# A change to a kernel

A Trainium2 kernel in Tile. Each change is traced through the code before it is run; then its result is given, and at the end why.

## The inputs

From the reference program:

~~~python
D_MODEL = 4096
BATCH = 1
SEQ = 256
DEPTH = 1
MIX_WIDTH = D_MODEL
NSA_WIDTH = D_MODEL // 2
GM_WIDTH = D_MODEL // 4
MEM_WIDTH = D_MODEL // 4
DH = 128
N_HEADS_NSA = NSA_WIDTH // DH
HEADS_PER_GROUP = 4
N_KV = N_HEADS_NSA // HEADS_PER_GROUP
KV_WIDTH = N_KV * DH
N_BRANCH = 3
CMP_LEN = 32
CMP_STRIDE = 16
SLC_BLOCK = 64
SLC_RATIO = SLC_BLOCK // CMP_STRIDE
TOP_N = 16
WINDOW = 512
Q_BLOCK = 128
CHUNK = 128
GM_GROUPS = 4
GM_DG = GM_WIDTH // GM_GROUPS
MEM_LEN = 256
MEM_HEADS = 4
MEM_DH = MEM_WIDTH // MEM_HEADS
LN_EPS = 1e-5
SPLIT_SIZES = (NSA_WIDTH,
               KV_WIDTH, KV_WIDTH,
               KV_WIDTH, KV_WIDTH,
               KV_WIDTH, KV_WIDTH,
               N_HEADS_NSA * N_BRANCH,
               NSA_WIDTH,
               GM_WIDTH, GM_WIDTH, GM_WIDTH,
               MEM_WIDTH, MEM_WIDTH)
IN_WIDTH = 2 * NSA_WIDTH + 6 * KV_WIDTH + N_HEADS_NSA * N_BRANCH + 3 * GM_WIDTH + 2 * MEM_WIDTH
_first_inputs = setup_inputs
~~~

The reference program's inputs, by name, type and shape:

~~~text
x: float32 [1, 256, 4096]
mem: float32 [1, 256, 4096]
w_in: float32 [4096, 12336]
w_cmp_k1: float32 [4096, 128]
w_cmp_k2: float32 [128, 128]
w_cmp_v1: float32 [4096, 128]
w_cmp_v2: float32 [128, 128]
pe_cmp_k: float32 [32, 128]
pe_cmp_v: float32 [32, 128]
gm_ln_g: float32 [1024]
gm_ln_b: float32 [1024]
w_spatial: float32 [4, 128, 128]
b_spatial: float32 [4, 128]
w_mem_kv: float32 [4096, 2048]
w_out: float32 [4096, 4096]
ln_g: float32 [4096]
ln_b: float32 [4096]
~~~

## The kernel

This version passes the check below.

~~~python
import heapq
from contextlib import ExitStack
import concourse.bass as bass
import concourse.tile as tile
from concourse import mybir
from concourse.masks import make_identity
from concourse._compat import with_exitstack
F32 = mybir.dt.float32
F32R = mybir.dt.float32r
AF = mybir.ActivationFunctionType
OP = mybir.AluOpType
AX = mybir.AxisListType
P = 128
D_MODEL = 4096
SEQ = 256
NT = SEQ // P
KT = D_MODEL // P
DH = 128
HEADS = 16
HG = 4
KV = 4
N_CMP = 15
CMP_STRIDE = 16
CMP_LEN = 32
GM_GROUPS = 4
LN_EPS = 1e-5
ALPHA = 2.0 ** 0.25
SCALE = DH ** -0.5
MSCALE = 256 ** -0.5
FAR = 1e30
GELU_C = 0.7978845608028654
GELU_A = 0.044715
O_Q, O_KC, O_VC, O_KS, O_VS, O_KW, O_VW, O_GATE = 0, 2048, 2560, 3072, 3584, 4096, 4608, 5120
O_ZN, O_U, O_V, O_ZG, O_QM, O_ZM = 5168, 7216, 8240, 9264, 10288, 11312
def slope(h):
    return 2.0 ** (-8.0 * (h + 1) / HEADS)
def bcast_rows(ap, n):
    return bass.AP(tensor=ap.tensor, offset=ap.offset, ap=[[0, P], [1, n]])
@with_exitstack
def decoder_layer(ctx: ExitStack, tc: tile.TileContext, x, mem, w_in, w_cmp_k1, w_cmp_k2, w_cmp_v1,
                  w_cmp_v2, pe_cmp_k, pe_cmp_v, gm_ln_g, gm_ln_b, w_spatial, b_spatial, w_mem_kv,
                  w_out, ln_g, ln_b, out):
    nc = tc.nc
    x2, mem2, out2 = x[0], mem[0], out[0]
    const = ctx.enter_context(tc.tile_pool(name="const", bufs=1))
    pages = ctx.enter_context(tc.tile_pool(name="pages", bufs=18))
    wp = ctx.enter_context(tc.tile_pool(name="wp", bufs=3))
    work = ctx.enter_context(tc.tile_pool(name="work", bufs=2))
    psum = ctx.enter_context(tc.tile_pool(name="psum", bufs=4, space=bass.MemoryType.PSUM))
    ctx.enter_context(tc.manual_schedule())
    def page(dtype, name):
        return pages.tile([P, 2048], dtype, name=name, tag="pg")
    def side_bank(name):
        return psum.tile([P, 512], F32, name=name, tag="sd", bufs=4)
    queue, seq, now = [], [0], [0]
    def later(fn, delay=1, cost=0.0):
        seq[0] += 1
        heapq.heappush(queue, (now[0] + delay, seq[0], cost, fn))
    def chain(items):
        items = [it if len(it) == 3 else (1,) + it for it in items]
        def go(i):
            items[i][2]()
            if i + 1 < len(items):
                later(lambda: go(i + 1), *items[i + 1][:2])
        later(lambda: go(0), *items[0][:2])
    BUDGET = 1.1
    def run_side():
        spent, kept = 0.0, []
        while queue and queue[0][0] <= now[0]:
            ready, s, cost, fn = heapq.heappop(queue)
            if cost and spent and spent + cost > BUDGET:
                kept.append((ready, s, cost, fn))
                continue
            spent += cost
            fn()
        for k in kept:
            heapq.heappush(queue, k)
    ident = const.tile([P, P], F32, name="ident")
    make_identity(nc, ident)
    eps = const.tile([P, 1], F32, name="eps")
    nc.gpsimd.memset(eps, LN_EPS)
    dist = const.tile([P, SEQ], F32, name="dist")
    nc.gpsimd.iota(dist, pattern=[[-1, SEQ]], base=P, channel_multiplier=1,
                   allow_small_or_imprecise_dtypes=True)
    nc.gpsimd.affine_select(dist, dist, pattern=[[-1, SEQ]], base=P, channel_multiplier=1,
                            compare_op=OP.is_ge, fill=FAR)
    distc = const.tile([P, NT, N_CMP], F32, name="distc")
    nc.gpsimd.iota(distc, pattern=[[P, NT], [-CMP_STRIDE, N_CMP]], base=1 - CMP_LEN,
                   channel_multiplier=1, allow_small_or_imprecise_dtypes=True)
    nc.gpsimd.affine_select(distc, distc, pattern=[[P, NT], [-CMP_STRIDE, N_CMP]], base=1 - CMP_LEN,
                            channel_multiplier=1, compare_op=OP.is_ge, fill=FAR)
    maskc = const.tile([P, NT, N_CMP], F32, name="maskc")
    nc.gpsimd.memset(maskc, 1.0)
    nc.gpsimd.affine_select(maskc, maskc, pattern=[[P, NT], [-CMP_STRIDE, N_CMP]], base=1 - CMP_LEN,
                            channel_multiplier=1, compare_op=OP.is_ge, fill=0.0)
    alibic = const.tile([P, NT, HEADS, N_CMP], F32, name="alibic")
    def build_alibic():
        for h in range(HEADS):
            nc.vector.tensor_scalar_mul(alibic[:, :, h, :], distc, -slope(h))
    fst = const.tile([P, NT, 8, 6], F32, name="fst")
    lnc = const.tile([P, NT, 35], F32R, name="lnc")
    mv = const.tile([P, NT, 5], F32, name="mv")
    nc.gpsimd.memset(lnc.bitcast(F32), 0.0)
    nc.gpsimd.memset(lnc[:, :, 2:35:32].bitcast(F32), 1.0)
    gates = const.tile([P, NT, HEADS * 3], F32, name="gates")
    kcT = const.tile([P, KV, N_CMP], F32, name="kcT")
    vcn = const.tile([N_CMP, KV, DH], F32, name="vcn")
    wsT = const.tile([P, GM_GROUPS, P], F32, name="wsT")
    bT = const.tile([P, GM_GROUPS], F32, name="bT")
    peT = const.tile([P, 2, CMP_LEN], F32, name="peT")
    w2 = const.tile([P, 2, DH], F32, name="w2")
    def load_small():
        pe = work.tile([P, 2, 512], F32, name="pe", tag="nat")
        ws = work.tile([P, 2, 512], F32, name="ws", tag="nat")
        wsv = ws[:, 0, :].rearrange("p (g s) -> p g s", g=GM_GROUPS)
        for k, (dst, src) in enumerate((
                (w2[:, 0, :], w_cmp_k2), (w2[:, 1, :], w_cmp_v2), (pe[:CMP_LEN, 0, :DH], pe_cmp_k),
                (pe[:CMP_LEN, 1, :DH], pe_cmp_v), (pe[:GM_GROUPS, 0, DH:2 * DH], b_spatial),
                (wsv, w_spatial.rearrange("g t s -> t g s")))):
            later(lambda dst=dst, src=src: nc.sync.dma_start(dst, src), k + 1)
        later(lambda: nc.gpsimd.affine_select(wsv, wsv, pattern=[[0, GM_GROUPS], [-1, P]], base=0,
                                              channel_multiplier=1, compare_op=OP.is_ge, fill=0.0), 8)
        def t1():
            ps = side_bank("ps_small")
            nc.tensor.transpose(ps[:, 0:CMP_LEN], pe[:CMP_LEN, 0, :DH], ident[:CMP_LEN, :CMP_LEN])
            nc.tensor.transpose(ps[:, 32:32 + CMP_LEN], pe[:CMP_LEN, 1, :DH], ident[:CMP_LEN, :CMP_LEN])
            nc.tensor.transpose(ps[:, 64:64 + GM_GROUPS], pe[:GM_GROUPS, 0, DH:2 * DH],
                                ident[:GM_GROUPS, :GM_GROUPS])
            later(lambda: (nc.vector.tensor_copy(peT.rearrange("p a l -> p (a l)"), ps[:, 0:64]),
                           nc.vector.tensor_copy(bT, ps[:, 64:64 + GM_GROUPS])))
        def t2():
            ps = side_bank("ps_ws")
            for g in range(GM_GROUPS):
                nc.tensor.transpose(ps[:, g * P:(g + 1) * P], wsv[:, g, :], ident)
            later(lambda: nc.scalar.activation(wsT.rearrange("p g t -> p (g t)"), ps, AF.Copy))
        later(t1, 9, 0.3)
        later(t2, 11, 0.5)
    def split_from(src, hi, lo):
        nc.scalar.activation(hi, src, AF.Copy)
        nc.vector.tensor_tensor(lo, src, hi.bitcast(F32), op=OP.subtract)
    def load_rows(src, kg, name, pieces=1):
        t = work.tile([P, NT, 512], F32, name=name, tag="nat")
        v = src[:, kg * 512:(kg + 1) * 512].rearrange("(t p) d -> p t d", p=P)
        for q in range(pieces):
            c = slice(q * 512 // pieces, (q + 1) * 512 // pieces)
            nc.sync.dma_start(t[:, :, c], v[:, :, c])
        return t
    def transposed_group(nat, pg, name, steps_between, after=lambda i: None):
        pv = pg.rearrange("p (b s t) -> p b s t", b=4, s=2)
        def half(i):
            ps = side_bank(name)
            for b in range(2):
                for t in range(NT):
                    c = (2 * i + b) * P
                    nc.tensor.transpose(ps[:, b * SEQ + t * P:b * SEQ + (t + 1) * P],
                                        nat[:, t, c:c + P], ident)
            pb = ps.rearrange("p (b t) -> p b t", b=2)
            def evac():
                split_from(pb, pv[:, 2 * i:2 * i + 2, 0, :], pv[:, 2 * i:2 * i + 2, 1, :])
            if steps_between:
                later(evac)
            else:
                evac()
        if steps_between:
            chain([(0.45, lambda: half(0)), (0.45, lambda: half(1))])
        else:
            for i in range(2):
                half(i)
                after(i)
    class Chunk:
        def __init__(self, w, col, width, ops, order, done, name):
            self.w, self.col, self.width, self.ops = w, col, width, ops
            self.order, self.done, self.name = order, done, name
            self.acc = None
    chunks = []
    memp = [None] * 8
    xp = [None] * 8
    yp = {}
    def x_op(kt, part, t, src):
        return src[kt // 4][:, ((kt % 4) * 2 + part) * SEQ + t * P:((kt % 4) * 2 + part) * SEQ + (t + 1) * P]
    natural = list(range(KT))
    def add(w, col, width, src, done, name, order=natural):
        chunks.append(Chunk(w, col, width, src, order, done, name))
    def to_nat(c, fn=None, name="nat"):
        t = work.tile([P, NT, 512], F32, name=name, tag="nat")
        for i in range(NT):
            if fn:
                fn(t[:, i, :], c.acc[i], i)
            else:
                nc.scalar.activation(t[:, i, :c.width], c.acc[i][:, :c.width], AF.Copy)
        return t
    def nat_to_T(nat, evac, name):
        def half(i):
            ps = side_bank(name)
            for b in range(2):
                for t in range(NT):
                    c = (2 * i + b) * P
                    nc.tensor.transpose(ps[:, b * SEQ + t * P:b * SEQ + (t + 1) * P], nat[:, t, c:c + P], ident)
            later(lambda: evac(i, ps))
        chain([(0.45, lambda: half(0)), (0.45, lambda: half(1))])
    kmT = [None]
    vm = [None]
    def done_km(j):
        def f(c):
            nat = to_nat(c)
            if j == 0:
                kmT[0] = page(F32, "kmT")
            kv = kmT[0].rearrange("p (b t) -> p b t", b=8)
            nat_to_T(nat, lambda i, ps: nc.vector.tensor_copy(
                kv[:, 4 * j + 2 * i:4 * j + 2 * i + 2, :], ps.rearrange("p (b t) -> p b t", b=2)), "ps_km")
        return f
    def done_vm(j):
        def f(c):
            if j == 0:
                vm[0] = page(F32, "vm")
            v = vm[0].rearrange("p (t n) -> p t n", t=NT)
            for i in range(NT):
                nc.scalar.activation(v[:, i, j * 512:(j + 1) * 512], c.acc[i], AF.Copy)
        return f
    def silu_nat(c, name):
        t = work.tile([P, NT, 512], F32, name=name, tag="nat")
        for i in range(NT):
            nc.scalar.activation(t[:, i, :], c.acc[i], AF.Sigmoid)
            nc.vector.tensor_tensor(t[:, i, :], c.acc[i], t[:, i, :], op=OP.mult)
        return t
    def half_T(dst, name):
        def evac(i, ps):
            nc.scalar.activation(dst[:, 2 * i:2 * i + 2, :].rearrange("p b t -> p (b t)"), ps, AF.Copy)
        return evac
    zmT, qmT = [None] * 2, [None] * 2
    def done_zm(j):
        def f(c):
            if j == 0:
                zmT[0] = page(F32, "zmT").rearrange("p (j b t) -> p j b t", j=2, b=4)
            nat_to_T(silu_nat(c, "zm"), half_T(zmT[0][:, j], "zm"), "ps_zm")
        return f
    def y_page(first, name):
        pg = page(F32R, name)
        yp[first // 4] = pg
        return pg.rearrange("p (b s t) -> p b s t", b=4, s=2)
    def gated(ps, z, dst, lo_dst, name):
        y = work.tile([P, 512], F32, name=name, tag="y")
        nc.vector.tensor_tensor(y.rearrange("p (b t) -> p b t", b=z.shape[1]), ps, z, op=OP.mult)
        yv = y.rearrange("p (b t) -> p b t", b=z.shape[1])
        later(lambda: split_from(yv, dst, lo_dst))
    def done_qm(j):
        def f(c):
            if j == 0:
                qmT[0] = page(F32, "qmT").rearrange("p (j b t) -> p j b t", j=2, b=4)
            def scaled(o, a, i):
                nc.scalar.activation(o, a, AF.Copy, scale=MSCALE)
            nat_to_T(to_nat(c, scaled, "qm"), half_T(qmT[0][:, j], "qm"), "ps_qm")
            later(lambda: mem_attention(j), 4, 0.0)
        return f
    def mem_attention(j):
        kv = kmT[0].rearrange("p (b t) -> p b t", b=8)
        vv = vm[0].rearrange("p (t n) -> p t n", t=NT)
        yv = y_page(24 + 4 * j, f"y_mem{j}")
        prob, pT, ops = {}, {}, []
        def scores(t):
            ps = side_bank("ps_ms")
            for hh in range(2):
                for b in range(2):
                    blk = 2 * hh + b
                    nc.tensor.matmul(ps[:, hh * SEQ:(hh + 1) * SEQ], qmT[0][:, j, blk, t * P:(t + 1) * P],
                                     kv[:, 4 * j + blk, :], start=(b == 0), stop=(b == 1))
            def soft():
                nm = work.tile([P, 8], F32, name="nm", tag="st", bufs=6)
                nc.vector.tensor_reduce(nm[:, 0:2], ps.rearrange("p (h m) -> p h m", h=2), axis=AX.X,
                                        op=OP.max, negate=True)
                pr = work.tile([P, 512], F32, name="pm", tag="sm", bufs=6)
                prob[t] = pr
                def exps():
                    for hh in range(2):
                        nc.scalar.activation(pr[:, hh * SEQ:(hh + 1) * SEQ], ps[:, hh * SEQ:(hh + 1) * SEQ], AF.Exp,
                                             bias=nm[:, hh:hh + 1], accum_out=nm[:, 2 + hh:3 + hh])
                def norm():
                    nc.vector.reciprocal(nm[:, 4:6], nm[:, 2:4])
                    for hh in range(2):
                        nc.vector.tensor_scalar_mul(pr[:, hh * SEQ:(hh + 1) * SEQ],
                                                    pr[:, hh * SEQ:(hh + 1) * SEQ], nm[:, 4 + hh:5 + hh])
                later(exps)
                later(norm, 2)
            later(soft)
        def trans(hh):
            ps = side_bank("ps_mt")
            for m in range(2):
                for t in range(NT):
                    nc.tensor.transpose(ps[:, m * SEQ + t * P:m * SEQ + (t + 1) * P],
                                        prob[t][:, hh * SEQ + m * P:hh * SEQ + (m + 1) * P], ident)
            pt = work.tile([P, 512], F32, name="pTm", tag="pT", bufs=3)
            pT[hh] = pt
            later(lambda: nc.scalar.activation(pt, ps, AF.Copy))
        def pv(hh):
            ps = side_bank("ps_mo")
            for b in range(2):
                for m in range(2):
                    n = ((2 * j + hh) * 2 + b) * P
                    nc.tensor.matmul(ps[:, b * SEQ:(b + 1) * SEQ], vv[:, m, n:n + P],
                                     pT[hh][:, m * SEQ:(m + 1) * SEQ], start=(m == 0), stop=(m == 1))
            later(lambda: gated(ps.rearrange("p (b t) -> p b t", b=2), zmT[0][:, j, 2 * hh:2 * hh + 2, :],
                                yv[:, 2 * hh:2 * hh + 2, 0, :], yv[:, 2 * hh:2 * hh + 2, 1, :], "ym"))
        chain([(1.7, lambda: scores(0)), (1.7, lambda: scores(1)), (0, lambda: None), (0, lambda: None),
               (0, lambda: None),
               (0.45, lambda: trans(0)), (0.45, lambda: trans(1)), (1.7, lambda: pv(0)), (1.7, lambda: pv(1))])
    def done_cmp(which):
        def f(c):
            nat = to_nat(c)
            pg = page(F32, f"blk{which}").rearrange("p (a g t) -> p a g t", a=2, g=KV)
            def evac(i, ps):
                for a in range(2):
                    pe = peT[:, which, a * CMP_STRIDE:(a + 1) * CMP_STRIDE]
                    nc.vector.tensor_tensor(
                        pg[:, a, 2 * i:2 * i + 2, :].rearrange("p g (j l) -> p (g j) l", l=CMP_STRIDE),
                        ps.rearrange("p (j l) -> p j l", l=CMP_STRIDE),
                        pe[:, None, :].to_broadcast([P, 32, CMP_STRIDE]), op=OP.add)
            nat_to_T(nat, evac, "ps_c")
            later(lambda: compress(which, pg), 4)
        return f
    def compress(which, pg):
        w1d = (w_cmp_k1, w_cmp_v1)[which]
        acc = [None]
        w1 = {}
        def load(i):
            w1[i] = page(F32, "w1").rearrange("p (l h) -> p l h", h=P)
            nc.sync.dma_start(w1[i], w1d[i * 2048:(i + 1) * 2048, :].rearrange("(l p) h -> p l h", p=P))
        def mm(i):
            if i == 0:
                acc[0] = side_bank("ps_h")
            for l in range(8 * i, 8 * i + 8):
                a, r = divmod(l, CMP_STRIDE)
                blk = pg[:, a].rearrange("p g (j l) -> p g j l", l=CMP_STRIDE)[:, :, a:a + N_CMP, r]
                nc.tensor.matmul(acc[0][:, :KV * N_CMP].rearrange("p (g j) -> p g j", g=KV), w1[i // 2][:, l % 16, :],
                                 blk, start=(l == 0), stop=(l == CMP_LEN - 1))
        n = KV * N_CMP
        t = work.tile([P, 6, n], F32, name="gelu", tag="gelu", bufs=1)
        def gelu():
            nc.scalar.activation(t[:, 0, :], acc[0][:, :n], AF.Copy)
            nc.vector.tensor_tensor(t[:, 1, :], t[:, 0, :], t[:, 0, :], op=OP.mult)
            nc.vector.tensor_tensor(t[:, 2, :], t[:, 1, :], t[:, 0, :], op=OP.mult)
            nc.vector.scalar_tensor_tensor(t[:, 3, :], t[:, 2, :], GELU_A, t[:, 0, :], op0=OP.mult, op1=OP.add)
            nc.scalar.activation(t[:, 4, :], t[:, 3, :], AF.Tanh, scale=GELU_C)
        def gelu2():
            nc.vector.tensor_scalar(t[:, 1, :], t[:, 4, :], 1.0, 0.5, op0=OP.add, op1=OP.mult)
            nc.vector.tensor_tensor(t[:, 5, :], t[:, 1, :], t[:, 0, :], op=OP.mult)
        def second():
            ps = side_bank("ps_c2")
            if which == 0:
                nc.tensor.matmul(ps[:, :n], w2[:, 0, :], t[:, 5, :], start=True, stop=True)
                later(lambda: nc.vector.tensor_copy(kcT.rearrange("p g j -> p (g j)"), ps[:, :n]))
            else:
                for g in range(KV):
                    nc.tensor.matmul(ps[:N_CMP, g * DH:(g + 1) * DH], t[:, 5, g * N_CMP:(g + 1) * N_CMP],
                                     w2[:, 1, :], start=True, stop=True)
                later(lambda: nc.vector.tensor_copy(vcn.rearrange("p g d -> p (g d)"), ps[:N_CMP, :]))
        load(0)
        load(1)
        chain([(0, lambda: None), (0.8, lambda: mm(0)), (0.8, lambda: mm(1)), (0.8, lambda: mm(2)),
               (0.8, lambda: mm(3)), (0, gelu), (0, lambda: None), (0, gelu2), (0.4, second)])
    kswT, vsw = [None], [None]
    def done_k(br):
        def f(c):
            if br == 0:
                kswT[0] = page(F32, "kswT").rearrange("p (g r t) -> p g r t", g=KV, r=2)
            nat = to_nat(c)
            def evac(i, ps):
                nc.scalar.activation(kswT[0][:, 2 * i:2 * i + 2, br, :], ps.rearrange("p (g t) -> p g t", g=2),
                                     AF.Copy)
            nat_to_T(nat, evac, "ps_k")
        return f
    def done_v(br, lo, hi, src=0):
        def f(c):
            if vsw[0] is None:
                vsw[0] = page(F32, "vsw").rearrange("p (r t n) -> p r t n", r=2, t=NT)
            for i in range(NT):
                nc.scalar.activation(vsw[0][:, br, i, lo:hi], c.acc[i][:, src:src + hi - lo], AF.Copy)
        return f
    def done_vg(c):
        done_v(1, 280, 512)(c)
        for i in range(NT):
            nc.scalar.activation(gates[:, i, :], c.acc[i][:, 232:280], AF.Sigmoid)
    zq = {}
    def done_zn(g):
        def f(c):
            zq[g] = page(F32, f"zq{g}").rearrange("p (a h t) -> p a h t", a=2, h=HG)
            nat_to_T(silu_nat(c, "zn"), half_T(zq[g][:, 0], "zn"), "ps_zn")
        return f
    def done_q(g):
        def f(c):
            def scaled(o, a, i):
                nc.scalar.activation(o, a, AF.Copy, scale=SCALE)
            nat_to_T(to_nat(c, scaled, "q"), half_T(zq[g][:, 1], "q"), "ps_q")
            later(lambda: nsa(g), 4)
        return f
    def nsa(g):
        yv = y_page(4 * g, f"y_nsa{g}")
        zT, qT = zq[g][:, 0], zq[g][:, 1]
        a, b = (nsa_block(g, t, yv, zT, qT) for t in range(NT))
        items = [a["cmp"], b["cmp"]] + a["scores"] + b["scores"][:2] + a["norm"] + b["scores"][2:]
        items += a["out"] + b["norm"] + b["out"]
        chain(items)
    def nsa_block(g, t, yv, zT, qT):
        nk = (t + 1) * P
        d = dist[:, SEQ - nk:]
        hu = 2 - t
        s = work.tile([P, 64], F32, name="coef", tag="coef", bufs=4)
        pc = work.tile([P, HG, 16], F32, name="pc", tag="pc", bufs=4)
        pcv = pc[:, :, :N_CMP]
        probs, pT, o = {}, {}, [None]
        def cmp_scores():
            ps = side_bank("ps_sc")
            for h in range(HG):
                nc.tensor.matmul(ps[:, h * N_CMP:(h + 1) * N_CMP], qT[:, h, t * P:(t + 1) * P], kcT[:, g, :],
                                 start=True, stop=True)
            def soft():
                nc.vector.tensor_tensor(pcv, ps[:, :HG * N_CMP].rearrange("p (h j) -> p h j", h=HG),
                                        alibic[:, t, 4 * g:4 * g + 4, :], op=OP.add)
                nc.vector.tensor_reduce(s[:, 48:52], pcv, axis=AX.X, op=OP.max, negate=True)
                nc.vector.tensor_tensor(pcv, pcv, s[:, 48:52, None].to_broadcast([P, HG, N_CMP]), op=OP.add)
            def fin():
                nc.vector.tensor_tensor(pcv, pcv, maskc[:, t, None, :].to_broadcast([P, HG, N_CMP]), op=OP.mult)
                nc.vector.tensor_reduce(s[:, 0:12:3], pcv, axis=AX.X, op=OP.add)
            later(soft, 1)
            later(lambda: nc.scalar.activation(pcv, pcv, AF.Exp), 2)
            later(fin, 3)
        def scores(u):
            ps = side_bank("ps_s")
            p = work.tile([P, hu, 2, nk], F32, name="p", tag="sm", bufs=6)
            psv = ps.rearrange("p (h r k) -> p h r k", h=hu, r=2)
            for i in range(hu):
                h = hu * u + i
                probs[h] = p[:, i]
                nc.tensor.matmul(psv[:, i], qT[:, h, t * P:(t + 1) * P], kswT[0][:, g, :, :nk], start=True, stop=True)
            def soft():
                for i in range(hu):
                    nc.vector.scalar_tensor_tensor(p[:, i], d[:, None, :].to_broadcast([P, 2, nk]),
                                                   -slope(4 * g + hu * u + i), psv[:, i], op0=OP.mult, op1=OP.add)
                nc.vector.tensor_reduce(s[:, 24 + 2 * hu * u:24 + 2 * hu * (u + 1)],
                                        p.rearrange("p h r k -> p (h r) k"), axis=AX.X, op=OP.max, negate=True)
            def exps():
                for i in range(hu):
                    h = hu * u + i
                    for r in range(2):
                        nc.scalar.activation(p[:, i, r], p[:, i, r], AF.Exp,
                                             bias=s[:, 24 + 2 * h + r:25 + 2 * h + r],
                                             accum_out=s[:, 3 * h + 1 + r:3 * h + 2 + r])
            later(soft, 1)
            later(exps, 2)
        def coefs():
            nc.vector.tensor_scalar_max(s[:, 0:12], s[:, 0:12], 1e-30)
            nc.vector.reciprocal(s[:, 12:24], s[:, 0:12])
            nc.vector.tensor_tensor(s[:, 12:24], s[:, 12:24], gates[:, t, 12 * g:12 * g + 12], op=OP.mult)
            nc.vector.tensor_tensor(pcv, pcv, s[:, 12:24:3, None].to_broadcast([P, HG, N_CMP]), op=OP.mult)
        def weigh(h):
            for r in range(2):
                nc.vector.tensor_scalar_mul(probs[h][:, r], probs[h][:, r], s[:, 13 + 3 * h + r:14 + 3 * h + r])
        def trans(r, kb):
            ps = side_bank("ps_pt")
            n = P if r < 2 else N_CMP
            for h in range(HG):
                src = probs[h][:, r, kb * P:(kb + 1) * P] if r < 2 else pcv[:, h]
                nc.tensor.transpose(ps[:n, h * P:(h + 1) * P], src, ident)
            pt = work.tile([P, 512], F32, name="pT", tag="pT", bufs=3)
            pT[r, kb] = pt
            later(lambda: nc.scalar.activation(pt[:n], ps[:n], AF.Copy))
        terms = [(2, 0)] + [(r, kb) for kb in range(t + 1) for r in range(2)]
        def pv(i):
            r, kb = terms[i]
            if i == 0:
                o[0] = side_bank("ps_o")
            w = vcn[:, g, :] if r == 2 else vsw[0][:, r, kb, g * DH:(g + 1) * DH]
            n = P if r < 2 else N_CMP
            nc.tensor.matmul(o[0], w, pT[r, kb][:n], start=(i == 0), stop=(i == len(terms) - 1))
            if i == len(terms) - 1:
                later(lambda: gated(o[0].rearrange("p (b t) -> p b t", b=HG), zT[:, :, t * P:(t + 1) * P],
                                    yv[:, :, 0, t * P:(t + 1) * P], yv[:, :, 1, t * P:(t + 1) * P], "yn"))
        out = [(1, 0.45, lambda: trans(*terms[0])), (0, 0.45, lambda: trans(*terms[1]))]
        for i in range(len(terms)):
            out.append((1, 0.86, lambda i=i: pv(i)))
            if i + 2 < len(terms):
                out.append((0, 0.2, lambda i=i: trans(*terms[i + 2])))
        return {"cmp": (0, 0.2, cmp_scores),
                "scores": [(1, 0.86, lambda u=u: scores(u)) for u in range(HG // hu)],
                "norm": [(2, 0, coefs), (1, 0, lambda: (weigh(0), weigh(1))), (1, 0, lambda: (weigh(2), weigh(3)))],
                "out": out}
    vraw, svb, gmst = [None], [None], [None]
    def done_gv(j):
        def f(c):
            if j == 0:
                vraw[0] = page(F32, "vraw").rearrange("p (t n) -> p t n", t=NT)
                gmst[0] = const.tile([P, NT, 2, 6], F32, name="gmst")
            for i in range(NT):
                nc.scalar.activation(vraw[0][:, i, j * 512:(j + 1) * 512], c.acc[i], AF.Copy)
                nc.vector.bn_stats(gmst[0][:, i, j, :], c.acc[i])
            if j == 1:
                gm_norm()
        return f
    def gm_norm():
        gb = [work.tile([P, 2, 512], F32, name=n, tag="nat") for n in ("gmg", "gmb")]
        gv = [t.rearrange("p a n -> p (a n)") for t in gb]
        nc.sync.dma_start(gv[0], bcast_rows(gm_ln_g, 1024))
        nc.sync.dma_start(gv[1], bcast_rows(gm_ln_b, 1024))
        mv = const.tile([P, NT, 4], F32, name="gmmv")
        def stats():
            for i in range(NT):
                nc.vector.bn_aggr(mv[:, i, 0:2], gmst[0][:, i].rearrange("p a s -> p (a s)"))
                nc.scalar.activation(mv[:, i, 2:3], mv[:, i, 1:2], AF.Sqrt, bias=eps)
        def stats2():
            for i in range(NT):
                nc.vector.reciprocal(mv[:, i, 3:4], mv[:, i, 2:3])
        def norm(i):
            v = vraw[0][:, i, :]
            nc.vector.tensor_scalar(v, v, mv[:, i, 0:1], mv[:, i, 3:4], op0=OP.subtract, op1=OP.mult)
        def affine(i, k, op):
            v = vraw[0][:, i, :]
            nc.vector.tensor_tensor(v, v, gv[k], op=op)
        def spatial(i, gp):
            ps = side_bank("ps_sv")
            for g in range(2):
                n = (2 * gp + g) * 256
                nc.tensor.matmul(ps[:, g * 256:(g + 1) * 256], wsT[:, 2 * gp + g, :], vraw[0][:, i, n:n + 256],
                                 start=True, stop=True)
            def evac():
                if svb[0] is None:
                    svb[0] = page(F32, "svb").rearrange("p (t n) -> p t n", t=NT)
                for g in range(2):
                    n = (2 * gp + g) * 256
                    nc.vector.tensor_scalar_add(svb[0][:, i, n:n + 256], ps[:, g * 256:(g + 1) * 256],
                                                bT[:, 2 * gp + g:2 * gp + g + 1])
            later(evac)
        items = [(0, stats), (0, lambda: None), (0, stats2), (0, lambda: norm(0)), (0, lambda: norm(1))]
        items += [(0, lambda i=i, k=k, op=op: affine(i, k, op)) for i in range(NT)
                  for k, op in ((0, OP.mult), (1, OP.add))]
        items += [(0.9, lambda i=i, gp=gp: spatial(i, gp)) for gp in range(2) for i in range(NT)]
        chain(items)
    def done_zg(j):
        def f(c):
            z = silu_nat(c, "zg")
            for i in range(NT):
                s = svb[0][:, i, j * 512:(j + 1) * 512]
                nc.vector.tensor_tensor(s, s, z[:, i, :], op=OP.mult)
        return f
    def done_u(j):
        def f(c):
            nat = work.tile([P, NT, 512], F32, name="yg", tag="nat")
            for i in range(NT):
                nc.vector.tensor_tensor(nat[:, i, :], c.acc[i], svb[0][:, i, j * 512:(j + 1) * 512], op=OP.mult)
            yv = y_page(16 + 4 * j, f"y_gm{j}")
            def evac(i, ps):
                split_from(ps.rearrange("p (b t) -> p b t", b=2), yv[:, 2 * i:2 * i + 2, 0, :],
                           yv[:, 2 * i:2 * i + 2, 1, :])
            nat_to_T(nat, evac, "ps_yg")
        return f
    res, gb = [None] * 4, [None] * 2
    xr, gr = {}, {}
    def res_of(i, n):
        return res[2 * i + n // 4][:, (n % 4) * 512:(n % 4 + 1) * 512]
    def before_out(n):
        xr[n] = load_rows(x2, n, "xr")
        gr[n] = work.tile([P, NT, 512], F32, name="gr", tag="nat")[:, 0, :]
        nc.sync.dma_start(gr[n], bcast_rows(ln_g[n * 512:(n + 1) * 512], 512))
    def load_gb(s):
        t = page(F32, "gbraw")
        gb[s] = page(F32R, "gb")
        nc.gpsimd.memset(t[0:35], 0.0)
        for p0 in (0, 32):
            for r, n, v in ((0, 2, ln_g), (2, 1, ln_b)):
                v = v[s * 2048:(s + 1) * 2048]
                nc.sync.dma_start(t[p0 + r:p0 + r + n], bass.AP(tensor=v.tensor, offset=v.offset,
                                                                ap=[[0, n], [1, 2048]]))
        def parts(q):
            c = slice(q * 512, (q + 1) * 512)
            nc.scalar.activation(gb[s][0:35, c], t[0:35, c], AF.Copy)
            nc.vector.tensor_tensor(gb[s][32:35, c], t[32:35, c], gb[s][32:35, c].bitcast(F32), op=OP.subtract)
        for q in range(4):
            later(lambda q=q: parts(q), 4 + 2 * q)
    def residual(n, i, acc):
        if n % 4 == 0:
            res[2 * i + n // 4] = page(F32, f"res{i}_{n}")
        r = res_of(i, n)
        nc.vector.scalar_tensor_tensor(r, xr[n][:, i, :], ALPHA, acc, op0=OP.mult, op1=OP.add)
        nc.vector.bn_stats(fst[:, i, n, :], r)
    def times_g(n, i):
        r = res_of(i, n)
        nc.vector.tensor_tensor(r, r, gr[n], op=OP.mult)
    def done_out(n):
        def f(c):
            residual(n, 0, c.acc[0])
            later(lambda: residual(n, 1, c.acc[1]), 1)
            later(lambda: times_g(n, 0), 2)
            later(lambda: times_g(n, 1), 3)
        return f
    lnr = [None] * NT
    def ln_coefs(i):
        nc.vector.bn_aggr(mv[:, i, 0:2], fst[:, i].rearrange("p a s -> p (a s)"))
        nc.scalar.activation(mv[:, i, 2:3], mv[:, i, 1:2], AF.Sqrt, bias=eps)
        nc.vector.reciprocal(mv[:, i, 3:4], mv[:, i, 2:3])
        nc.vector.scalar_tensor_tensor(mv[:, i, 4:5], mv[:, i, 0:1], -1.0, mv[:, i, 3:4], op0=OP.mult, op1=OP.mult)
        nmr = mv[:, i, 4:5].to_broadcast([P, 2])
        nc.vector.tensor_copy(lnc[:, i, 0:33:32], nmr)
        nc.vector.tensor_tensor(lnc[:, i, 1:34:32], nmr, lnc[:, i, 0:33:32].bitcast(F32), op=OP.subtract)
    def ln_rows(i):
        ps = side_bank("ps_lnc")
        nc.tensor.transpose(ps[:35, :P], lnc[:, i, :].bitcast(F32), ident)
        lnr[i] = work.tile([35, P], F32R, name="lnr", tag="lnr", bufs=2)
        nc.vector.tensor_copy(lnr[i], ps[:35, :P])
    def ln_piece(i, n):
        ps = side_bank("ps_ln")
        c = slice((n % 4) * 512, (n % 4 + 1) * 512)
        nc.tensor.matmul(ps, lnr[i], gb[n // 4][0:35, c], start=True, stop=True)
        def out():
            r = res_of(i, n)
            nc.vector.scalar_tensor_tensor(r, r, mv[:, i, 3:4], ps, op0=OP.mult, op1=OP.add)
            nc.sync.dma_start(out2[i * P:(i + 1) * P, n * 512:(n + 1) * 512], r)
        return out
    for j in range(2):
        add(w_mem_kv, 512 * j, 512, memp, done_km(j), f"km{j}")
    for j in range(2):
        add(w_mem_kv, 1024 + 512 * j, 512, memp, done_vm(j), f"vm{j}")
    for j in range(2):
        add(w_in, O_ZM + 512 * j, 512, xp, done_zm(j), f"zm{j}")
    for j in range(2):
        add(w_in, O_QM + 512 * j, 512, xp, done_qm(j), f"qm{j}")
    add(w_in, O_KC, 512, xp, done_cmp(0), "kc")
    add(w_in, O_VC, 512, xp, done_cmp(1), "vc")
    add(w_in, O_KS, 512, xp, done_k(0), "ks")
    add(w_in, O_VS, 512, xp, done_v(0, 0, 512), "vs")
    add(w_in, O_KW, 512, xp, done_k(1), "kw")
    add(w_in, O_VW, 280, xp, done_v(1, 0, 280), "vw")
    add(w_in, O_VW + 280, 280, xp, done_vg, "vg")
    for g in range(KV):
        add(w_in, O_ZN + 512 * g, 512, xp, done_zn(g), f"zn{g}")
        add(w_in, O_Q + 512 * g, 512, xp, done_q(g), f"q{g}")
    for j in range(2):
        add(w_in, O_V + 512 * j, 512, xp, done_gv(j), f"gv{j}")
    for j in range(2):
        add(w_in, O_ZG + 512 * j, 512, xp, done_zg(j), f"zg{j}")
    for j in range(2):
        add(w_in, O_U + 512 * j, 512, xp, done_u(j), f"u{j}")
    y_order = list(range(24, 32)) + list(range(0, 16)) + list(range(16, 24))
    for n in range(8):
        add(w_out, 512 * n, 512, yp, done_out(n), f"out{n}", y_order)
    KG = 2
    LEAD = 4
    NS = KT // KG
    steps = [(c, k) for c in chunks for k in range(0, KT, KG)]
    nsteps = len(steps)
    tail = nsteps - NS
    raw, parts = {}, {}
    def load(i, pieces=1):
        if i >= nsteps:
            return
        c, k = steps[i]
        t = wp.tile([P, KG, 512], F32, name="w", tag="w", bufs=4)
        r0 = c.order[k] * P
        src = c.w[r0:r0 + KG * P, c.col:c.col + c.width].rearrange("(k p) n -> p k n", p=P)
        for q in range(pieces):
            ks = slice(q * KG // pieces, (q + 1) * KG // pieces)
            nc.sync.dma_start(t[:, ks, :c.width], src[:, ks])
        raw[i] = t
    def split(i, j):
        if i >= nsteps:
            return
        c = steps[i][0]
        if i >= tail and i % 3:
            if j == 0:
                parts[i] = page(F32R, "wt").rearrange("p (j s n) -> p j s n", j=KG, s=2)
            hi, lo = parts[i][:, j, 0], parts[i][:, j, 1]
        else:
            hi = wp.tile([P, 512], F32R, name="wh", tag="wh", bufs=4)
            lo = wp.tile([P, 512], F32R, name="wl", tag="wl", bufs=4)
        split_from(raw[i][:, j, :c.width], hi[:, :c.width], lo[:, :c.width])
        parts[i, j] = hi, lo
    def products(i, j, tiles=range(NT)):
        c, k = steps[i]
        hi, lo = parts[i, j]
        kt = c.order[k + j]
        first, last = k + j == 0, k + j == KT - 1
        for t in tiles:
            a = c.acc[t][:, :c.width]
            xh, xl = x_op(kt, 0, t, c.ops), x_op(kt, 1, t, c.ops)
            nc.tensor.matmul(a, xh, lo[:, :c.width], start=first, stop=False)
            nc.tensor.matmul(a, xl, hi[:, :c.width], start=False, stop=False)
            nc.tensor.matmul(a, xh, hi[:, :c.width], start=False, stop=last)
    mnat = {}
    mnat[0] = load_rows(mem2, 0, "mn", 2)
    load(0, 2)
    mnat[1] = load_rows(mem2, 1, "mn")
    load(1)
    load(2)
    memp[0] = page(F32R, "mem0")
    transposed_group(mnat[0], memp[0], "ps_m", False, lambda i: split(0, i))
    for i in range(tail):
        now[0] = i
        c, k = steps[i]
        if k == 0:
            c.acc = [psum.tile([P, 512], F32, name=f"acc{t}", tag="acc", bufs=4) for t in range(NT)]
        load(i + 3)
        if i < 16 and i % 2 == 0 and i // 2 + 2 < 8:
            mnat[i // 2 + 2] = load_rows(mem2, i // 2 + 2, "mn")
        if c.name.startswith("out") and k == 12:
            before_out(int(c.name[3:]))
        if c.name in ("out2", "out3") and k == 8:
            load_gb(int(c.name[3:]) - 2)
        split(i + 1, 0)
        products(i, 0)
        split(i + 1, 1)
        products(i, 1)
        if i < 16 and i % 2 == 0 and i // 2 + 1 < 8:
            g = i // 2 + 1
            memp[g] = page(F32R, f"mem{g}")
            transposed_group(mnat[g], memp[g], "ps_m", False)
        if i == 17:
            build_alibic()
            load_small()
        if c.name == "vm1" and k % 4 == 0:
            g = k // 4
            xp[g] = page(F32R, f"x{g}")
            nat = load_rows(x2, g, "xn")
            later(lambda nat=nat, g=g: transposed_group(nat, xp[g], "ps_x", True), 1)
        if k == KT - KG:
            later(lambda c=c: c.done(c), 1)
        run_side()
    c = chunks[-1]
    c.acc = [psum.tile([P, 512], F32, name=f"acc{t}", tag="acc", bufs=4) for t in range(NT)]
    side = []
    for k in range(NS + LEAD):
        i = tail + k
        now[0] = i
        load(i + 3)
        if k == 6:
            before_out(7)
            nc.scalar.activation(mv[:, 0, 2:3], eps, AF.Sqrt)
        split(i + 1, 0)
        if k < NS:
            products(i, 0, (0,))
        if k >= LEAD:
            products(i - LEAD, 0, (1,))
        split(i + 1, 1)
        if k < NS:
            products(i, 1, (0,))
        if k >= LEAD:
            products(i - LEAD, 1, (1,))
        if k == NS - 1:
            residual(7, 0, c.acc[0])
            ln_coefs(0)
        if k == NS:
            times_g(7, 0)
            ln_rows(0)
        if k > NS:
            side += [ln_piece(0, n) for n in range(3 * (k - NS - 1), min(8, 3 * (k - NS)))]
            for f in side:
                f()
            side = []
        run_side()
    assert not queue, len(queue)
    residual(7, 1, c.acc[1])
    ln_coefs(1)
    times_g(7, 1)
    ln_rows(1)
    for n in range(8):
        ln_piece(1, n)()
_INS = ["x", "mem", "w_in", "w_cmp_k1", "w_cmp_k2", "w_cmp_v1", "w_cmp_v2", "pe_cmp_k", "pe_cmp_v",
        "gm_ln_g", "gm_ln_b", "w_spatial", "b_spatial", "w_mem_kv", "w_out", "ln_g", "ln_b"]
_OUTS = [((1, SEQ, D_MODEL), "float32")]
def kernel(**inputs):
    import numpy as _np
    import concourse.bacc as _bacc
    import concourse.tile as _tile
    from concourse import mybir as _mybir
    from concourse.bass_utils import run_bass_kernel_spmd as _run
    nc = _bacc.Bacc("TRN2", target_bir_lowering=False, num_devices=1, dynamic_dma_scratch_size=1024)
    arrays, args = {}, []
    for name in _INS:
        a = _np.ascontiguousarray(inputs[name])
        arrays[f"in_{name}_dram"] = a
        args.append(nc.dram_tensor(f"in_{name}_dram", a.shape, _mybir.dt.from_np(a.dtype), kind="ExternalInput").ap())
    for i, (shape, dtype) in enumerate(_OUTS):
        dt = _mybir.dt.from_np(_np.dtype(dtype))
        args.append(nc.dram_tensor(f"out_{i}_dram", shape, dt, kind="ExternalOutput").ap())
    with _tile.TileContext(nc) as tc:
        decoder_layer(tc, *args)
    r = _run(nc, [arrays], core_ids=[0])
    return r.results[0]["out_0_dram"]
~~~

## The check

Each version is built for the chip and then run in the instruction-level simulator with its race detector on. The run must end, and the outputs must be finite and agree with the reference within bounds. A version can fail by a data race, a semaphore race, a deadlock, NaN or inf, wrong values, a read of memory that it has not written, or a refusal by the build. The simulator fills memory that was never written with NaN and refuses most reads of bytes that still belong to an earlier tile. Tile gives a tile its slot at its first write; tiles of one tag take their slots in the order in which the code first writes them, while other ready work may be reordered; a deadlock over slots is found when the kernel is built.

## Change 1, to the kernel above

~~~diff
--- before.py
+++ after.py
@@ -43,7 +43,7 @@
     nc = tc.nc
     x2, mem2, out2 = x[0], mem[0], out[0]
     const = ctx.enter_context(tc.tile_pool(name="const", bufs=1))
-    pages = ctx.enter_context(tc.tile_pool(name="pages", bufs=18))
+    pages = ctx.enter_context(tc.tile_pool(name="pages", bufs=16))
     wp = ctx.enter_context(tc.tile_pool(name="wp", bufs=3))
     work = ctx.enter_context(tc.tile_pool(name="work", bufs=2))
     psum = ctx.enter_context(tc.tile_pool(name="psum", bufs=4, space=bass.MemoryType.PSUM))
~~~

### Trace

1. The diff has one hunk: `pages = ...bufs=18` becomes `bufs=16`. It touches tag "pg" of pool "pages" only, whose tiles are [P, 2048] of 4-byte elements, 8 KiB per partition each. SBUF use falls by 16 KiB. No PSUM bank, shape or explicit semaphore changes.

2. Space: the pool shrinks, so no overflow arises. The question is whether more than 16 pages must be live at once.

3. Numbering: KG = 2, so NS = 16 steps per chunk. km, vm, zm and qm fill steps 0-127; kc 128, vc 144, ks 160, vs 176, kw 192, vw 208, vg 224; zn0 240, q0 256, zn1 272, q1 288, zn2 304, q2 320, zn3 336, q3 352, gv0 368, gv1 384. `later(lambda c=c: c.done(c), 1)` runs each done in the step after its chunk ends.

4. First trips: `memp` takes 8 pages by step 12, kmT 9, vm 10. Does `xp` in vm1 push this to 18? `xp[g]` is created at step 48+2g but first written by an evac near 51+2g, while `memp[g]` is last read by vm1 at step 49+2g. Each x page therefore follows the death of a mem page, and the level stays near 10. This point closes.

5. Memory branch: 8 x pages, kmT, vm, zmT (step 80), qmT (112), y_mem0, y_mem1 make 14. `mem_attention(1)` starts at 132 and ends near 143, freeing four: 10 remain. Each compress adds blk plus two w1 pages: 13. This fits.

6. NSA start: kswT (written from about 178) and vsw (192) give 12 that last: 8 x, 2 y_mem, kswT, vsw. zq0 at 256 makes 13, y_nsa0 14. zq1, made at 288, makes 15 while nsa(0) runs from 276 to about 302. The first head group fits.

7. Second group: y_nsa1 comes from nsa(1) at 308, after zq0 has died. zq2, made at 320 and first written near 322, finds 12 + y_nsa0 + y_nsa1 + zq1, and is the 16th. The pool is exactly full, still without a stall.

8. Third group: zq1 dies when nsa(1) ends near 334. `nsa(2)` is called near 340. Its chain delays are: a scores 2, b scores 2, a norm 2+1+1, b scores 2, a out 4. So block 0's last `pv` falls near 354, `gated` near 355, and the `split_from` writing y_nsa2 near 356. Meanwhile `done_zn(3)` at 352 makes zq3, first written by `half_T` near 354.

9. Count there: 8 x + 2 y_mem + kswT + vsw + y_nsa0 + y_nsa1 + zq2 = 15; zq3 is the 16th, y_nsa2 the 17th. Can any page die first? The x pages are read until u1 ends at 463; the y pages are read by out0 and after; kswT and vsw are read by nsa(3). zq2 is read as `zT[:, :, t * P:(t + 1) * P]` in block 1's `gated`, roughly ten steps after the y_nsa2 write.

10. Could zq2's last reader go ahead of the blocked write? The code emits block 1's `gated` on VectorE after block 0's `split_from`, whose subtract is also VectorE and reads the blocked `hi`. Block 1's `pT` copies are ScalarE work emitted behind the blocked ScalarE copy. The kernel enters `tc.manual_schedule()`, which points to emitted order; the Trainium skill's PSUM text calls the ScalarE and VectorE queues strict FIFO. So the release of zq2 sits behind the write that waits for it: a cycle.

11. Does the count agree with the passing constant? In nsa(3), from 372, live are 12 + y_nsa0..2 + zq3 = 16; `vraw` at 384 is 17, and y_nsa3 near 388 is 18, while nsa(3) still needs zq3, kswT and vsw. That peak equals the old 18 exactly. With 16, even had y_nsa2 got a slot, vraw's ScalarE copies would stand in front of nsa(3)'s remaining ScalarE work.

12. Later places: after nsa(3) the output phase reuses x pages for res, gb and gbraw, with x dead after 463; these are not needed for the verdict.

13. Weighing: no race or stale read comes from fewer slots, since Tile orders reuse by release. Small shifts from `BUDGET` do not remove the overlap of zq2, zq3 and y_nsa2. The expected failure is a slot deadlock over tag "pg", found while the kernel is built, first at y_nsa2's first write.

Verdict before the run: it deadlocks (chance of passing: 4 in 100).

### Result

The version deadlocked.

~~~text
DeadlockException: Deadlock detected!
Tile y_nsa2_8820 (needed by I-9356, InstActivation from kernel.py::139) is waiting for a slot of tag 'pg' of pool 'pages' (bufs=16); all of that tag's slots are held by kswT_4703, vsw_5073, x0_1411, x1_1461, x2_1520, x3_1581, x4_1642, x5_1703, x6_1764, x7_1825, y_mem0_3107, y_mem1_3535, y_nsa0_6988, y_nsa1_7904, zq2_8271, zq3_9187.
Tile w_9410 (needed by I-9411, InstDMACopy from kernel.py::659) is waiting for a slot of tag 'w' (without tag= or offset=, a tile's tag is its name) of pool 'wp' (bufs=4); all of that tag's slots are held by w_9306, w_9330, w_9358, w_9384.
If the tiles on a line above must be live at the same time, raise bufs= for their tag or give some of them another tag.
  line 781, in kernel: with _tile.TileContext(nc) as tc:
~~~

## Trying a fix

Steps 8 to 10 found it: `y_nsa2_8820` waits at I-9356 while `zq2_8271` and `zq3_9187` fill the last of 16 slots. The repair must write y_nsa pages only after zq's last read, and trim the tail's four `wt` pages likewise.

~~~diff
--- before.py
+++ after.py
@@ -239,9 +239,12 @@
         yp[first // 4] = pg
         return pg.rearrange("p (b s t) -> p b s t", b=4, s=2)
-    def gated(ps, z, dst, lo_dst, name):
+    def gated(ps, z, dst, lo_dst, name, held=None, flush=True):
         y = work.tile([P, 512], F32, name=name, tag="y")
         nc.vector.tensor_tensor(y.rearrange("p (b t) -> p b t", b=z.shape[1]), ps, z, op=OP.mult)
         yv = y.rearrange("p (b t) -> p b t", b=z.shape[1])
-        later(lambda: split_from(yv, dst, lo_dst))
+        held = [] if held is None else held
+        held.append((yv, dst, lo_dst))
+        if flush:
+            later(lambda: [split_from(*h) for h in held])
     def done_qm(j):
         def f(c):
@@ -396,9 +399,10 @@
         yv = y_page(4 * g, f"y_nsa{g}")
         zT, qT = zq[g][:, 0], zq[g][:, 1]
-        a, b = (nsa_block(g, t, yv, zT, qT) for t in range(NT))
+        held = []
+        a, b = (nsa_block(g, t, yv, zT, qT, held) for t in range(NT))
         items = [a["cmp"], b["cmp"]] + a["scores"] + b["scores"][:2] + a["norm"] + b["scores"][2:]
         items += a["out"] + b["norm"] + b["out"]
         chain(items)
-    def nsa_block(g, t, yv, zT, qT):
+    def nsa_block(g, t, yv, zT, qT, held):
         nk = (t + 1) * P
         d = dist[:, SEQ - nk:]
@@ -474,5 +478,6 @@
             if i == len(terms) - 1:
                 later(lambda: gated(o[0].rearrange("p (b t) -> p b t", b=HG), zT[:, :, t * P:(t + 1) * P],
-                                    yv[:, :, 0, t * P:(t + 1) * P], yv[:, :, 1, t * P:(t + 1) * P], "yn"))
+                                    yv[:, :, 0, t * P:(t + 1) * P], yv[:, :, 1, t * P:(t + 1) * P], "yn",
+                                    held, t == NT - 1))
         out = [(1, 0.45, lambda: trans(*terms[0])), (0, 0.45, lambda: trans(*terms[1]))]
         for i in range(len(terms)):
@@ -663,8 +668,11 @@
             return
         c = steps[i][0]
-        if i >= tail and i % 3:
+        if i >= tail and i % 3 == 1:
             if j == 0:
                 parts[i] = page(F32R, "wt").rearrange("p (j s n) -> p j s n", j=KG, s=2)
             hi, lo = parts[i][:, j, 0], parts[i][:, j, 1]
+        elif i >= tail and i % 3 == 2:
+            hi = work.tile([P, 512], F32R, name="th", tag="sm", bufs=6)
+            lo = work.tile([P, 512], F32R, name="tl", tag="pT" if j else "sm", bufs=3 if j else 6)
         else:
             hi = wp.tile([P, 512], F32R, name="wh", tag="wh", bufs=4)
~~~

Both `split_from` calls now follow block 1's `gated`, so y_nsa2 takes zq2's slot; both "y" slots hold the products meanwhile. `vraw` at 384 needs kswT, last read near 382, making exactly 16. The tail holds 8 y, 4 res, 2 gb and 2 `wt` pages, again 16; two steps' other halves fit the idle six "sm" and three "pT" slots. The exact fit is the main risk, especially if kswT's last read slips past `vraw`. Chance of passing: 86 in 100.

The patched version passed the check.

The pass confirms that sixteen `pg` slots suffice for the patched version, which was not run on a chip. The patch cures the fault and keeps `bufs=16`. It gives up the overlap of block 0's `split_from` with block 1's work, and moves two of the tail's four live `wt` pages to the "sm" and "pT" tags. No run tested either hunk group alone, so the tail's need for its mend is shown by count only.

## Why change 1 failed

The message itself states the rule: tiles that must live at the same time need that many slots of their tag. A slot returns only after its tile's last access, read or write, so a write can get no slot when the last accesses of all the holders wait for that write, directly or behind it in an engine's queue. With `bufs=18`, y_nsa2 had a slot while both zq pages lived.

The `w` line is likely a consequence: the weight copies in `split` also queue on ScalarE.

On a chip. The build stops while the instructions are being ordered, so no program exists and nothing reaches a chip.

The trace in hindsight. Steps 8 to 10 decided it; step 9's list of holders agrees with the message.

Step 7 is false in one detail: zq2 "is the 16th". By the code's delays zq2 is first written near 322 and y_nsa1 near 324, so zq2 is the 15th and y_nsa1 the 16th; the total of 16 stands. Step 6 has the same slip: zq1 is first written near 290 and y_nsa0 near 292, so zq1 is the 14th and y_nsa0 the 15th; the total of 15 stands.

Step 10 inferred from the name `tc.manual_schedule()`, whose code is not printed, that emitted order holds; the reported cycle agrees with that.

Step 11 is false where nsa(3) "still needs zq3, kswT and vsw" at vraw: by the delays kswT is last read near 382, before vraw at 384. So `vraw` would take kswT's slot without a stall. The peak there is 17, at y_nsa3, not 18, and with y_nsa3 written after zq3's last read it is 16, as the patched version's pass bears out.

Step 12 passed over the tail, where 8 y, 4 res, 2 gb and 4 `wt` pages make 18. The build of change 1 stopped before it reached that tail.

The trace did not foresee the `w` line.

To carry over. When a change lowers `bufs` of a tag shared by many long-lived tiles, list by name the tiles live at each first write, through the last overlap of loop stages and the tail, and, where the slots are full, check that at least one holder can be released without waiting for the blocked write, directly or behind it in an engine's queue.
